# A change to a kernel

A Trainium2 kernel in Tile for eight cores. Each change is traced through the code before it is run; then its result is given, and at the end why.

## The inputs

From the reference program:

~~~python
D_MODEL = 1024
BATCH = 1
SEQ = 512
DEPTH = 2
GRID_W = 64
ROPE_THETA = 10000.0
Q_BLOCK = 128
EPS = 1e-6
N_MIXERS = 2
N_MEM = 256
MEM_HEADS = 4
MEM_HEAD_DIM = 128
MEM_W = MEM_HEADS * MEM_HEAD_DIM
MLA_HEADS = 8
MLA_Q_RANK = 384
MLA_KV_RANK = 256
MLA_NOPE = 128
MLA_ROPE = 64
MLA_V = 128
MLA_IN_W = MLA_Q_RANK + MLA_KV_RANK + MLA_ROPE
GQA_HEADS = 8
GQA_KV_HEADS = 2
GQA_HEAD_DIM = 128
GQA_Q_W = GQA_HEADS * GQA_HEAD_DIM
GQA_KV_W = GQA_KV_HEADS * GQA_HEAD_DIM
GQA_IN_W = GQA_Q_W + 2 * GQA_KV_W
MIX_W = MLA_HEADS * MLA_V + MEM_W
D_FF = -(-8 * D_MODEL // (3 * 256)) * 256
kernel_name = "hybrid_mla_gqa_memory_encoder"
_drawn_inputs = setup_float32
def setup_float32(seed: int = 0) -> dict:
    key = jax.random.key(0)
    ks = iter(jax.random.split(key, 32))
    n_mla = (DEPTH + 1) // 2
    n_gqa = DEPTH // 2
    def w(shape, fan_in):
        return jax.random.normal(next(ks), shape, jnp.float32) * (fan_in ** -0.5)
    def gain(shape):
        return 1.0 + 0.05 * jax.random.normal(next(ks), shape, jnp.float32)
    return {
        "x": jax.random.normal(next(ks), (BATCH, SEQ, D_MODEL), jnp.float32),
        "mem": jax.random.normal(next(ks), (BATCH, N_MEM, D_MODEL), jnp.float32),
        "mem_norm": gain((D_MODEL,)),
        "norm_mix": gain((DEPTH, D_MODEL)),
        "norm_ffn": gain((DEPTH, D_MODEL)),
        "w_out": w((DEPTH, MIX_W, D_MODEL), MIX_W),
        "w_mem_kv": w((DEPTH, D_MODEL, 2 * MEM_W), D_MODEL),
        "memq_norm": gain((DEPTH, MEM_HEAD_DIM)),
        "memk_norm": gain((DEPTH, MEM_HEAD_DIM)),
        "w_gate_up": w((DEPTH, D_MODEL, 2 * D_FF), D_MODEL),
        "w_down": w((DEPTH, D_FF, D_MODEL), D_FF),
        "mla_w_in": w((n_mla, D_MODEL, MLA_IN_W + MEM_W), D_MODEL),
        "mla_q_a_norm": gain((n_mla, MLA_Q_RANK)),
        "mla_w_q_b": w((n_mla, MLA_Q_RANK, MLA_HEADS * (MLA_NOPE + MLA_ROPE)), MLA_Q_RANK),
        "mla_kv_a_norm": gain((n_mla, MLA_KV_RANK)),
        "mla_w_kv_b": w((n_mla, MLA_KV_RANK, MLA_HEADS * (MLA_NOPE + MLA_V)), MLA_KV_RANK),
        "mla_q_norm": gain((n_mla, MLA_NOPE + MLA_ROPE)),
        "mla_k_norm": gain((n_mla, MLA_NOPE + MLA_ROPE)),
        "gqa_w_in": w((n_gqa, D_MODEL, GQA_IN_W + MEM_W), D_MODEL),
        "gqa_q_norm": gain((n_gqa, GQA_HEAD_DIM)),
        "gqa_k_norm": gain((n_gqa, GQA_HEAD_DIM)),
    }
def setup_float32(seed=0):
    import zlib
    import numpy as np
    out = dict(_drawn_inputs(seed))
    spreads = {}
    factors = {'mem_norm': 8.0,
     'norm_mix': 5.588,
     'memq_norm': 8.0,
     'memk_norm': 8.0,
     'mla_q_a_norm': 8.0,
     'mla_kv_a_norm': 8.0,
     'mla_q_norm': 8.0,
     'mla_k_norm': 8.0,
     'gqa_q_norm': 8.0,
     'gqa_k_norm': 8.0}
    for name, (base, spread) in spreads.items():
        noise = np.random.default_rng([zlib.crc32(name.encode()), seed]).standard_normal(out[name].shape)
        drawn = base * np.exp(spread * noise) if base else spread * noise
        out[name] = __import__('jax').numpy.asarray(drawn.astype(out[name].dtype))
    for name, factor in factors.items():
        out[name] = (out[name] * factor).astype(out[name].dtype)
    return out
def setup_inputs():
    return {k: jnp.asarray(v).astype(jnp.bfloat16) for k, v in setup_float32(0).items()}
~~~

## The kernel

This version passes the check below.

~~~python
import numpy as np
import concourse.bass as bass
from concourse import mybir
from concourse.masks import make_identity
ALL = ("core_a", "core_b", "hbm")
F32 = mybir.dt.float32
F32R = mybir.dt.float32r
F16 = mybir.dt.float16
BF = mybir.dt.bfloat16
I32 = mybir.dt.int32
A = mybir.AluOpType
ACT = mybir.ActivationFunctionType
X = mybir.AxisListType.X
GROUPS = [list(range(8))]
EPS = 1e-6
def input_shard_spec():
    return {
        "x": (None, ALL, None),
        "mla_w_q_b": (None, None, ALL),
        "mla_w_kv_b": (None, None, ALL),
        "w_down": (None, ALL, None),
    }
SHARE = {}
for _tag, _names in {
    "A": "allcq allp0 allp1", "B": "mhl allsa", "Bh": "mg32 allh0 allh1", "C": "kq part0 part1 allsb", "E": "wm0 tab1",
    "F": "memt wm1", "G": "allkv acts0 payk acts1", "H": "sqk sqk1", "I": "sqq allkv1", "J": "xg0 qpt sqq1",
    "K": "allmq allr0 allr1", "N": "xT0 x2_0 x2_1", "O": "x1_0 x1_1", "sqx": "sqx0 sqx1 sq1", "xh": "xh0 xh1 xg1",
    "cat": "cat0 cat1", "rf": "rf0 rf1", "r2": "rd0 rd1", "vf": "vf0 vf1", "ao": "ao0 ao1", "xo": "xo tg fina",
    "xhl": "xhl finb", "tc_": "sqc t1_1", "tm": "tm_a paymq payq1", "tq": "tq t1_0", "allk": "allk allq1", "vt": "vt0 vt1",
    "q1": "mr t2_0 t2_1", "cg32": "cg32 k1", "payq": "payq kvs", "x3b": "sqkm x3b",
}.items():
    for _n in _names.split():
        SHARE[_n] = _tag
def _rope_tables(dim):
    pos = np.arange(512)
    row, col = (pos // 64).astype(np.float32), (pos % 64).astype(np.float32)
    ad = dim // 2
    inv = np.float32(10000.0) ** (-np.arange(0, ad, 2, dtype=np.float32) / np.float32(ad))
    ar, ac = row[:, None] * inv, col[:, None] * inv
    c = np.concatenate([np.cos(ar), np.cos(ar), np.cos(ac), np.cos(ac)], 1)
    s = np.concatenate([-np.sin(ar), np.sin(ar), -np.sin(ac), np.sin(ac)], 1)
    return c.T.astype(np.float32), s.T.astype(np.float32)
def _partner(d, w):
    return d ^ w
def kernel(tc, ins, outs):
    nc = tc.nc
    V, S, P, T = nc.vector, nc.scalar, nc.gpsimd, nc.tensor
    pid = nc.sync.partition_id()
    cm, sm = _rope_tables(64)
    cg, sg = _rope_tables(128)
    d_mla = nc.inline_tensor(np.concatenate([cm, sm], 0), name="rope_mla")
    d_gqa = nc.inline_tensor(np.concatenate([cg, sg], 1).astype(np.float16), name="rope_gqa")
    perm = np.zeros((128, 256), np.float16)
    for m in range(128):
        perm[_partner(m, 32), m] = 1
        perm[m if m < 64 else _partner(m - 64, 16), 128 + m] = 1
    d_perm = nc.inline_tensor(perm, name="perms")
    d_mask = nc.inline_tensor(
        np.repeat(np.stack([np.arange(8) < 4, np.arange(8) >= 4], 1).astype(np.float32)[:, None], 128, 1), name="halves")
    with tc.sbuf_pool(name="w", bufs=1) as wp, tc.sbuf_pool(name="a", bufs=1) as ap, \
         tc.sbuf_pool(name="r", bufs=2) as rp, tc.psum_pool(name="ps", bufs=8) as pp:
        def psum(dt=F32):
            n = 512 if dt == F32 else 1024
            return pp.tile([128, n], dt, name="ps", tag="ps")
        def sb(shape, dt, name):
            return ap.tile(shape, dt, name=name, tag=SHARE.get(name, name))
        def bc(ap2, n):
            return ap2.unsqueeze(2).to_broadcast([ap2.shape[0], ap2.shape[1], n])
        def mid(ap2, n):
            return ap2.unsqueeze(1).to_broadcast([ap2.shape[0], n, ap2.shape[1]])
        dma = nc.sync.dma_start
        xo = sb([128, 1024], BF, "xo")
        dma(out=xo[0:64, :], in_=ins["x"][0])
        G1 = sb([64, 128], BF, "G1")
        G2 = sb([64, 128], BF, "G2")
        V.memset(G1[:], 0.0)
        V.memset(G2[:], 0.0)
        gcol, fill = {}, [0, 0]
        def grow(g, names, ap_, n, w=128):
            o = fill[g]
            (S.dma_start, dma)[g](out=(G1, G2)[g][o:o + n, 0:w], in_=ap_)
            fill[g] += n
            for i, (name, c) in enumerate(names):
                gcol[name] = 64 * g + o + c
        grow(0, [(("mix", 0), 0), (("mix", 1), 8)], ins["norm_mix"].rearrange("l (k p) -> (l k) p", p=128), 16)
        grow(0, [("kva", 0)], ins["mla_kv_a_norm"][0].rearrange("(k p) -> k p", p=128), 2)
        grow(0, [("qa", 0)], ins["mla_q_a_norm"][0].rearrange("(k p) -> k p", p=128), 3)
        grow(0, [("qpe", 0)], ins["mla_q_norm"][:, 128:192], 1, 64)
        grow(0, [("kpe", 0)], ins["mla_k_norm"][:, 128:192], 1, 64)
        grow(0, [("gq", 0)], ins["gqa_q_norm"][:, :], 1)
        grow(0, [("gk", 0)], ins["gqa_k_norm"][:, :], 1)
        win0 = wp.tile([128, 8, 1280], BF, name="win0", tag="W2")
        src = ins["mla_w_in"][0].rearrange("(k p) n -> p k n", p=128)
        dma(out=win0[:, :, 0:256], in_=src[:, :, 384:640])
        dma(out=win0[:, :, 256:640], in_=src[:, :, 0:384])
        dma(out=win0[:, :, 640:704], in_=src[:, :, 640:704])
        tm_o = sb([128, 64], F32, "tm_o")
        dma(out=tm_o[:], in_=d_mla[:, bass.ds(pid * 64, 64)])
        perms = sb([128, 2, 128], F16, "perms")
        dma(out=perms[:], in_=d_perm[:, :].rearrange("p (a n) -> p a n", a=2))
        wkv = wp.tile([128, 2, 256], BF, name="wkv")
        dma(out=wkv[:], in_=ins["mla_w_kv_b"][0].rearrange("(k p) n -> p k n", p=128))
        wq = wp.tile([128, 3, 256], BF, name="wq")
        dma(out=wq[:, :, 0:192], in_=ins["mla_w_q_b"][0].rearrange("(k p) n -> p k n", p=128))
        memt = sb([128, 2, 1024], BF, "memt")
        dma(out=memt[:], in_=ins["mem"][0].rearrange("(t p) n -> p t n", p=128))
        wm = [sb([128, 8, 2, 128], BF, "wm0"), None]
        mcol = (pid % 4) * 128
        def load_wm(l):
            for i in range(2):
                dma(out=wm[l][:, :, i, :],
                    in_=ins["w_mem_kv"][l].rearrange("(k p) n -> p k n", p=128)[:, :, bass.ds(mcol + i * 512, 128)])
        load_wm(0)
        grow(1, [("mem", 0)], ins["mem_norm"].rearrange("(k p) -> k p", p=128), 8)
        grow(1, [(("ffn", 0), 0), (("ffn", 1), 8)], ins["norm_ffn"].rearrange("l (k p) -> (l k) p", p=128), 16)
        grow(1, [("memq", 0)], ins["memq_norm"][:, :], 2)
        grow(1, [("memk", 0)], ins["memk_norm"][:, :], 2)
        grow(1, [("qn", 0)], ins["mla_q_norm"][:, 0:128], 1)
        grow(1, [("kn", 0)], ins["mla_k_norm"][:, 0:128], 1)
        hm = sb([128, 2], F32, "hm")
        dma(out=hm[:], in_=d_mask[bass.ds(pid, 1), :, :].rearrange("a p o -> (a p) o"))
        tm_a = sb([128, 512], F32, "tm_a")
        dma(out=tm_a[:], in_=d_mla[:, :])
        id32 = sb([128, 128], F32, "id32")
        make_identity(nc, id32[:])
        idb = sb([128, 128], BF, "idb")
        V.tensor_copy(out=idb[:], in_=id32[:])
        idh = sb([128, 128], F16, "idh")
        V.tensor_copy(out=idh[:], in_=id32[:])
        onesb = sb([128, 128], BF, "onesb")
        V.memset(onesb[:], 1.0)
        onesr = sb([128, 128], F32R, "onesr")
        V.tensor_copy(out=onesr[:], in_=onesb[:])
        Mdup = sb([128, 128], F32, "Mdup")
        for a in range(2):
            for b in range(2):
                V.tensor_copy(out=Mdup[a * 64:a * 64 + 64, b * 64:b * 64 + 64], in_=id32[a * 64:a * 64 + 64, a * 64:a * 64 + 64])
        gains = sb([128, 128], F32, "gains")
        def gc(name, n):
            return gains[:, gcol[name]:gcol[name] + n]
        def rsqrt(out, v):
            shp = list(v.shape)
            ti = rp.tile(shp, I32, name="rs_i")
            V.tensor_scalar(out=ti[:], in0=v.bitcast(I32), scalar1=1, scalar2=None, op0=A.logical_shift_right)
            V.tensor_scalar(out=out.bitcast(I32), in0=ti[:], scalar1=-1, scalar2=0x5F3759DF, op0=A.mult, op1=A.add)
            t = rp.tile(shp, F32, name="rs_t")
            for _ in range(2):
                V.tensor_mul(out=t[:], in0=out, in1=out)
                V.scalar_tensor_tensor(out=t[:], in0=t[:], scalar=-0.5, in1=v, op0=A.mult, op1=A.mult)
                V.scalar_tensor_tensor(out=out, in0=t[:], scalar=1.5, in1=out, op0=A.add, op1=A.mult)
        def collective(n, *dsts):
            return tc.collective(replica_groups=GROUPS, shared_outs=list(dsts), sems=n)
        def send(cc, i, dst, src_, pattern, kind="repeat"):
            inc = cc.remote_dma_broadcast_einops(dst, src_, remote_sem=cc.sems[i], **{kind: pattern})
            cc.wait_inc(cc.sems[i], inc, acquire=[dst])
        def gate(dst, src_):
            dma(out=dst, in_=src_)
        mhl = sb([128, 2, 8, 256], F16, "mhl")
        mg32 = sb([128, 2, 8, 128], F32, "mg32")
        junk = sb([128, 1024], BF, "junk")
        msm = sb([128, 2], F32, "msm")
        ssm = sb([128, 2], F32, "ssm")
        def mem_in(mt):
            mps = psum(BF)
            for k in range(8):
                T.transpose(mps[:, k * 128:(k + 1) * 128], memt[:, mt, k * 128:(k + 1) * 128], idb[:])
            V.tensor_mul(out=mg32[:, mt], in0=mps[:].rearrange("p (k t) -> p k t", k=8), in1=bc(gc("mem", 8), 128))
            S.copy(out=mhl[:, 0, :, mt * 128:mt * 128 + 128], in_=mg32[:, mt])
        def mem_lo():
            for mt in range(2):
                sl = slice(mt * 128, mt * 128 + 128)
                V.tensor_sub(out=mhl[:, 1, :, sl], in0=mg32[:, mt], in1=mhl[:, 0, :, sl])
        def mem_ms():
            for mt in range(2):
                S.activation(out=junk[:], in_=memt[:, mt, :], func=ACT.Square, accum_out=ssm[:, mt:mt + 1])
            V.tensor_scalar(out=msm[:], in0=ssm[:], scalar1=1.0 / 1024, scalar2=EPS, op0=A.mult, op1=A.add)
        def mem_k(l, ps, nhl):
            for hl in range(nhl):
                for k in range(8):
                    T.matmul(ps[:, 0:256], lhsT=wm[l][:, k, 0, :], rhs=mhl[:, hl, k, :], start=(k == 0 and hl == 0), stop=(k == 7 and hl == nhl - 1))
        def mem_v(l, ps, nhl):
            for mt in range(2):
                for hl in range(nhl):
                    for k in range(8):
                        T.matmul(ps[:, mt * 128:128 + mt * 128], lhsT=mhl[:, hl, k, mt * 128:mt * 128 + 128], rhs=wm[l][:, k, 1, :],
                                 start=(k == 0 and hl == 0), stop=(k == 7 and hl == nhl - 1))
        def mem_norm(l, ps, kdt):
            sqkm = sb([128, 256], F32R, "sqkm")
            S.activation(out=sqkm[:], in_=ps[:, 0:256], func=ACT.Square)
            st_ = psum()
            for mt in range(2):
                T.matmul(st_[:, mt * 2:mt * 2 + 2], lhsT=sqkm[:, mt * 128:mt * 128 + 128], rhs=onesr[:, 0:2], start=True, stop=True)
            vs = sb([128, 4], F32, f"vs{l}")
            V.tensor_scalar(out=vs[:, 0:2], in0=msm[:], scalar1=EPS, scalar2=None, op0=A.mult)
            V.scalar_tensor_tensor(out=vs[:, 0:2], in0=st_[:, 0:4].rearrange("p (b two) -> p b two", two=2)[:, :, 0], scalar=1.0 / 128,
                                   in1=vs[:, 0:2], op0=A.mult, op1=A.add)
            V.tensor_copy(out=vs[:, 2:4], in_=msm[:])
            rs = sb([128, 4], F32, f"rsm{l}")
            rsqrt(rs[:], vs[:])
            rkm = spread(rs[:, 0:2], 2)
            rks = rp.tile([128, 256], F32, name="rks", bufs=1)
            S.copy(out=rks[:], in_=rkm)
            km = sb([128, 256], kdt, f"km{l}")
            V.scalar_tensor_tensor(out=km[:], in0=ps[:, 0:256], scalar=gmem[:, l:l + 1], in1=rks[:], op0=A.mult, op1=A.mult)
            return km, rs
        def mem_vs(l, ps, rs):
            vm = sb([128, 2, 128], F16, f"vm{l}")
            for mt in range(2):
                S.mul(out=vm[:, mt], in_=ps[:, mt * 128:128 + mt * 128], mul=rs[:, 2 + mt:3 + mt])
            return vm
        def spread(cols, n):
            hl = rp.tile([128, 2, n], BF, name=f"sprd{n}")
            V.tensor_copy(out=hl[:, 0], in_=cols)
            V.tensor_sub(out=hl[:, 1], in0=cols, in1=hl[:, 0])
            ps = psum()
            for t in range(n):
                for i in range(2):
                    T.matmul(ps[:, t * 128:(t + 1) * 128], lhsT=hl[:, i, t:t + 1].to_broadcast([128, 128]), rhs=idb[:],
                             start=(i == 0), stop=(i == 1))
            return ps[:, 0:n * 128]
        def mem_scores(qm, km, sc):
            ps = psum()
            for b in range(2):
                T.matmul(ps[:, b * 256:(b + 1) * 256], lhsT=qm[:, b * 128:(b + 1) * 128], rhs=km[:], start=True, stop=True)
            ps3 = ps[:].rearrange("p (b w) -> p b w", b=2)
            mx = rp.tile([128, 2], F32, name="mxm")
            V.reduce_max(out=mx[:], in_=ps3, axis=X)
            V.tensor_mul(out=mx[:], in0=mx[:], in1=sc[:, 1])
            sm_ = rp.tile([128, 2], F32, name="smm")
            pe = rp.tile([128, 512], F16, name="pe")
            for b in range(2):
                S.activation(out=pe[:, b * 256:(b + 1) * 256], in_=ps3[:, b, :], func=ACT.Exp,
                             bias=mx[:, b:b + 1], scale=sc[:, 0, b:b + 1], accum_out=sm_[:, b:b + 1])
            rc = rp.tile([128, 2], F32, name="rcm")
            V.reciprocal(out=rc[:], in_=sm_[:])
            pr = rp.tile([128, 512], F16, name="pr")
            for b in range(2):
                V.tensor_scalar(out=pr[:, b * 256:(b + 1) * 256], in0=pe[:, b * 256:(b + 1) * 256], scalar1=rc[:, b:b + 1], scalar2=None, op0=A.mult)
            return pr
        def mem_values(pr, vm, ao):
            tp = psum(F16)
            for j in range(4):
                T.transpose(tp[:, j * 128:(j + 1) * 128], pr[:, j * 128:(j + 1) * 128], idh[:])
            pt = rp.tile([128, 4, 128], F16, name="pt")
            V.tensor_copy(out=pt[:].rearrange("p a b -> p (a b)"), in_=tp[:, 0:512])
            po = psum()
            for b in range(2):
                for mt in range(2):
                    T.matmul(po[:, b * 128:(b + 1) * 128], lhsT=vm[:, mt, :], rhs=pt[:, b * 2 + mt, :], start=(mt == 0), stop=(mt == 1))
            for i in range(2):
                S.mul(out=ao[:, i * 4:i * 4 + 4, 1, :], in_=po[:, 0:256].rearrange("p (s t) -> p s t", s=4), mul=hm[:, i:i + 1])
        g1 = psum(BF)
        T.transpose(g1[:, 0:64], G1[:], idb[0:64, 0:64])
        xps = psum(BF)
        for k in range(8):
            T.transpose(xps[:, k * 64:(k + 1) * 64], xo[0:64, k * 128:(k + 1) * 128], idb[0:64, 0:64])
        V.tensor_copy(out=gains[:, 0:64], in_=g1[:, 0:64])
        xps3 = xps[:, 0:512].rearrange("p (k t) -> p k t", k=8)
        xg = sb([128, 8, 64], F32, "xg0")
        V.tensor_mul(out=xg[:], in0=xps3, in1=bc(gc(("mix", 0), 8), 64))
        xhl = sb([128, 2, 8, 64], BF, "xhl")
        V.tensor_copy(out=xhl[:, 0], in_=xg[:])
        V.tensor_sub(out=xhl[:, 1], in0=xg[:], in1=xhl[:, 0])
        sqx0 = sb([128, 8, 2, 64], BF, "sqx0")
        for i in range(2):
            S.activation(out=sqx0[:, :, i], in_=xps3, func=ACT.Square)
        xT = sb([128, 8, 64], F32, "xT0")
        S.copy(out=xT[:], in_=xps3)
        for i in range(2):
            S.copy(out=win0[:, :, 704:768].rearrange("p k (b i w) -> p k b i w", b=2, i=2)[:, :, :, i],
                          in_=win0[:, :, 640:704].rearrange("p k (b i w) -> p k b i w", b=2, i=2)[:, :, :, 1 - i])
            S.copy(out=wq[:, :, 192:256].rearrange("p k (b i w) -> p k b i w", b=2, i=2)[:, :, :, i],
                          in_=wq[:, :, 128:192].rearrange("p k (b i w) -> p k b i w", b=2, i=2)[:, :, :, 1 - i])
        gsw_i = sb([128, 4], BF, "gsw_i")
        V.tensor_copy(out=gsw_i[:], in_=gc("qpe", 4))
        gps = psum()
        T.matmul(gps[:, 0:2], lhsT=perms[:, 1, :], rhs=gsw_i[:, 0:2], start=True, stop=True)
        T.matmul(gps[:, 2:4], lhsT=perms[:, 0, :], rhs=gsw_i[:, 2:4], start=True, stop=True)
        gsw = sb([128, 4], F32, "gsw")
        V.tensor_copy(out=gsw[:], in_=gps[:, 0:4])
        def proj0(ps, blk, col):
            for k in range(8):
                for hl in range(2):
                    T.matmul(ps[:, blk * 64:(blk + 1) * 64], lhsT=win0[:, k, col:col + 128], rhs=xhl[:, hl, k, :],
                             start=(k == 0 and hl == 0), stop=(k == 7 and hl == 1))
        sqc = sb([128, 5, 2, 64], F32R, "sqc")
        cg32 = sb([128, 5, 64], F32, "cg32")
        paykv = sb([128, 2, 2, 64], BF, "paykv")
        payq = sb([128, 2, 3, 64], BF, "payq")
        pay2 = sb([128, 70], F32, "pay2")
        allkv = sb([128, 2, 2, 8, 64], BF, "allkv")
        allcq = sb([128, 2, 3, 8, 64], BF, "allcq")
        allk = sb([128, 8, 70], F32, "allk")
        allmq = sb([128, 8, 64], F32, "allmq")
        cc_ = collective(4, allkv[:], allcq[:], allk[:], allmq[:])
        cc = cc_.__enter__()
        if True:
            pkv = psum()
            for b in range(2):
                proj0(pkv, b, b * 128)
            pkv3 = pkv[:, 0:128].rearrange("p (b t) -> p b t", b=2)
            V.tensor_mul(out=cg32[:, 0:2], in0=pkv3, in1=bc(gc("kva", 2), 64))
            V.tensor_copy(out=paykv[:, 0], in_=cg32[:, 0:2])
            V.tensor_sub(out=paykv[:, 1], in0=cg32[:, 0:2], in1=paykv[:, 0])
            send(cc, 0, allkv[:].rearrange("p h j r t -> p (h j) r t"), paykv[:].rearrange("p h j t -> p (h j) t"), "R p j t -> S p j R t")
            for i in range(2):
                S.activation(out=sqc[:, 0:2, i], in_=pkv3, func=ACT.Square)
            pq = psum()
            for b in range(3):
                proj0(pq, b, 256 + b * 128)
            pq3 = pq[:, 0:192].rearrange("p (b t) -> p b t", b=3)
            V.tensor_mul(out=cg32[:, 2:5], in0=pq3, in1=bc(gc("qa", 3), 64))
            V.tensor_copy(out=payq[:, 0], in_=cg32[:, 2:5])
            V.tensor_sub(out=payq[:, 1], in0=cg32[:, 2:5], in1=payq[:, 0])
            send(cc, 1, allcq[:].rearrange("p h j r t -> p (h j) r t"), payq[:].rearrange("p h j t -> p (h j) t"), "R p j t -> S p j R t")
            for i in range(2):
                S.activation(out=sqc[:, 2:5, i], in_=pq3, func=ACT.Square)
            pk = psum()
            proj0(pk, 0, 640)
            g2 = psum(BF)
            T.transpose(g2[:, 0:64], G2[:], idb[0:64, 0:64])
            V.tensor_copy(out=gains[:, 64:128], in_=g2[:, 0:64])
            mem_in(0)
            kt = sb([128, 64], F32, "kt")
            V.scalar_tensor_tensor(out=kt[:], in0=pk[:, 0:64], scalar=gsw[:, 1:2], in1=tm_o[:], op0=A.mult, op1=A.mult)
            sqp = sb([128, 64], F32R, "sqp")
            S.activation(out=sqp[:], in_=pk[:, 0:64], func=ACT.Square)
            st = psum()
            for k in range(8):
                T.matmul(st[:, 0:64], lhsT=onesb[:], rhs=sqx0[:, k, 0], start=(k == 0), stop=(k == 7))
            for k in range(8):
                T.matmul(st[:, 132:134], lhsT=sqx0[:, k].rearrange("p a t -> p (a t)"), rhs=onesb[:, 0:2], start=(k == 0), stop=(k == 7))
            T.matmul(st[:, 64:128], lhsT=onesr[:], rhs=sqp[:], start=True, stop=True)
            for j in range(5):
                c = 128 if j < 2 else 130
                T.matmul(st[:, c:c + 2], lhsT=sqc[:, j].rearrange("p a t -> p (a t)"), rhs=onesr[:, 0:2],
                         start=(j in (0, 2)), stop=(j in (1, 4)))
            T.matmul(pk[:, 64:128], lhsT=Mdup[:], rhs=kt[:], start=True, stop=True)
            e2b = sb([128, 64], F32, "e2b")
            V.tensor_scalar(out=e2b[:], in0=st[:, 0:64], scalar1=EPS / 1024, scalar2=EPS * EPS, op0=A.mult, op1=A.add)
            e2 = sb([128, 1], F32, "e2")
            V.tensor_scalar(out=e2[:], in0=st[:, 132:133], scalar1=EPS / 1024, scalar2=EPS * EPS, op0=A.mult, op1=A.add)
            v65 = sb([128, 66], F32, "v65")
            V.scalar_tensor_tensor(out=v65[:, 0:64], in0=st[:, 64:128], scalar=1.0 / 128, in1=e2b[:], op0=A.mult, op1=A.add)
            V.tensor_scalar(out=v65[:, 64:65], in0=st[:, 128:129], scalar1=1.0 / 256, scalar2=e2[:], op0=A.mult, op1=A.add)
            V.tensor_scalar(out=v65[:, 65:66], in0=st[:, 130:131], scalar1=1.0 / 384, scalar2=e2[:], op0=A.mult, op1=A.add)
            r65 = sb([128, 66], F32, "r65")
            rsqrt(r65[:], v65[:])
            V.tensor_scalar(out=pay2[:, 64:66], in0=v65[:, 65:66].to_broadcast([128, 2]), scalar1=EPS, scalar2=None, op0=A.mult)
            V.tensor_scalar(out=pay2[:, 66:67], in0=v65[:, 64:65], scalar1=EPS, scalar2=None, op0=A.mult)
            V.tensor_copy(out=pay2[:, 67:68], in_=r65[:, 64:65])
            V.tensor_copy(out=pay2[:, 68:70], in_=e2[:].to_broadcast([128, 2]))
            V.tensor_mul(out=pay2[:, 0:64], in0=pk[:, 64:128], in1=r65[:, 0:64])
            send(cc, 2, allk[:], pay2[:], "R p f -> S p R f")
            mem_in(1)
            mem_lo()
        gate(win0[0:1, 0, 768:769], payq[0:1, 1, 0, 0:1])
        dma(out=win0[:, :, 768:1280], in_=src[:, :, 704:1216])
        tg = sb([128, 2, 512], F16, "tg")
        dma(out=tg[:], in_=d_gqa[:, :].rearrange("p (a n) -> p a n", a=2))
        def load_wout(l, src_):
            wo = wp.tile([128, 12, 1024], BF, name=f"wout{l}", tag="W1")
            so = ins["w_out"][l].rearrange("(k p) n -> p k n", p=128)
            gate(wo[0:1, 0:12:4, 0], src_[:, 0:3])
            for k in (8, 0, 4):
                dma(out=wo[:, k:k + 4, :], in_=so[:, k:k + 4, :])
            return wo
        def load_ffn(l, src_):
            wg = wp.tile([128, 8, 2, 352], BF, name=f"wgu{l}")
            sg_ = ins["w_gate_up"][l].rearrange("(k p) n -> p k n", p=128)
            wd = wp.tile([128, 3, 1024], BF, name=f"wdn{l}")
            gate(wg[0:1, 0, 0:2, 0], src_[:, 0:2])
            gate(wd[0:1, 0:3:2, 0], src_[:, 0:2])
            for h in range(2):
                dma(out=wg[:, :, h, :], in_=sg_[:, :, bass.ds(pid * 352 + h * 2816, 352)])
            dma(out=wd[:, 0:2, :], in_=ins["w_down"][l, 0:256].rearrange("(k p) n -> p k n", p=128))
            dma(out=wd[0:96, 2, :], in_=ins["w_down"][l, 256:352])
            return wg, wd
        ff = [None, None]
        wo0 = load_wout(0, allcq[0:1, 0, 0, 0, :])
        wm[1] = sb([128, 8, 2, 128], BF, "wm1")
        gate(wm[1][0:1, 0, 0:2, 0], allcq[0:1, 0, 0, 0, 0:2])
        load_wm(1)
        ff[0] = load_ffn(0, allcq[0:1, 0, 0, 0, :])
        gnope = sb([128, 1], F32, "gnope")
        V.tensor_mul(out=gnope[:], in0=gc("qn", 1), in1=gc("kn", 1))
        gmem = sb([128, 2], F32, "gmem")
        V.tensor_mul(out=gmem[:], in0=gc("memq", 2), in1=gc("memk", 2))
        tq = sb([128, 512], F32, "tq")
        S.mul(out=tq[:], in_=tm_a[:], mul=gsw[:, 0:1])
        def wide(ps, w, nj, c, src_):
            for j in range(nj):
                for hl in range(2):
                    T.matmul(ps[:], lhsT=w[:, j, c:c + 128], rhs=src_[:, hl, j], start=(j == 0 and hl == 0), stop=(j == nj - 1 and hl == 1))
        def stats(ps, srcs):
            n = len(srcs)
            for t in range(4):
                for i, s_ in enumerate(srcs):
                    o = (t * n + i) * 2
                    T.matmul(ps[:, o:o + 2], lhsT=s_[:, t * 128:(t + 1) * 128], rhs=onesr[:, 0:2], start=True, stop=True)
            return ps[:, 0:8 * n].rearrange("p (t i two) -> p t i two", t=4, i=n)[:, :, :, 0]
        def mem_q_stats(ps, sq):
            for b in range(2):
                T.matmul(ps[:, 64 + b * 2:66 + b * 2], lhsT=sq[:, b * 128:(b + 1) * 128], rhs=onesr[:, 0:2], start=True, stop=True)
            return ps[:, 64:68].rearrange("p (b two) -> p b two", two=2)[:, :, 0]
        def scales(r, n, name, d):
            sc = sb([128, 2, n], F32, name)
            for i, sgn in enumerate((1.0, -1.0)):
                V.tensor_scalar(out=sc[:, i], in0=r, scalar1=sgn * d ** -0.5, scalar2=None, op0=A.mult)
            return sc
        pkn, pvv, pqn, pqp = psum(), psum(), psum(), psum()
        wide(pkn, wkv, 2, 0, allkv)
        sqk = sb([128, 512], F32R, "sqk")
        S.activation(out=sqk[:], in_=pkn[:], func=ACT.Square)
        for t in range(4):
            for j in range(2):
                for hl in range(2):
                    T.matmul(pvv[:, t * 128:(t + 1) * 128], lhsT=allkv[:, hl, j, 2 * t:2 * t + 2].rearrange("p r t -> p (r t)"),
                             rhs=wkv[:, j, 128:256], start=(j == 0 and hl == 0), stop=(j == 1 and hl == 1))
        wide(pqn, wq, 3, 0, allcq)
        sqq = sb([128, 2, 512], F32R, "sqq")
        S.activation(out=sqq[:, 0], in_=pqn[:], func=ACT.Square)
        wide(pqp, wq, 3, 128, allcq)
        S.activation(out=sqq[:, 1], in_=pqp[:], func=ACT.Square)
        qpt = sb([128, 512], F32, "qpt")
        V.tensor_mul(out=qpt[:], in0=pqp[:], in1=tq[:])
        kq = sb([128, 4, 512], F32R, "kq")
        kT, qT, qpT, kpT = (kq[:, i, :] for i in range(4))
        S.copy(out=qT, in_=pqn[:])
        est = sb([128, 4, 6], F32, "est")
        for h in range(2):
            V.tensor_copy(out=est[h * 64:h * 64 + 64], in_=allk[h * 64:h * 64 + 64, h::2, 64:70])
        P.tensor_copy(out=kpT.rearrange("p (r t) -> p r t", r=8), in_=allk[:, :, 0:64])
        sps = stats(psum(), [sqq[:, 0], sqq[:, 1], sqk[:]])
        vst = sb([128, 4, 3], F32, "vst")
        V.scalar_tensor_tensor(out=vst[:], in0=sps, scalar=1.0 / 128, in1=est[:, :, 0:3], op0=A.mult, op1=A.add)
        r3 = sb([128, 4, 3], F32, "r3")
        rsqrt(r3[:].rearrange("p a b -> p (a b)"), vst[:].rearrange("p a b -> p (a b)"))
        pmk0 = psum()
        mem_k(0, pmk0, 2)
        rr = sb([128, 8], F32, "rr")
        V.tensor_copy(out=rr[:, 0:4], in_=r3[:, :, 2])
        V.tensor_mul(out=rr[:, 4:8], in0=r3[:, :, 0], in1=r3[:, :, 1])
        V.tensor_mul(out=rr[:, 4:8], in0=rr[:, 4:8], in1=vst[:, :, 0])
        rkp = spread(rr[:, 0:4], 4)
        rhp = spread(rr[:, 4:8], 4)
        def mem_q_send0():
            pm = psum()
            for b in range(4):
                proj0(pm, b, 768 + b * 128)
            paymq = sb([128, 8, 64], F32, "paymq")
            for i in range(2):
                S.mul(out=paymq[:, i * 4:i * 4 + 4], in_=pm[:, 0:256].rearrange("p (h t) -> p h t", h=4), mul=hm[:, i:i + 1])
            send(cc, 3, allmq[:], paymq[:], "R p S t -> S p R t", "rearrange")
            cc_.__exit__(None, None, None)
        mem_ms()
        scq = scales(r3[:, :, 0], 4, "scq", 192)
        rk = rp.tile([128, 512], F32, name="gn")
        S.copy(out=rk[:], in_=rkp)
        mem_q_send0()
        V.tensor_mul(out=qpT, in0=qpt[:], in1=rhp)
        V.scalar_tensor_tensor(out=kT, in0=pkn[:], scalar=gnope[:], in1=rk[:], op0=A.mult, op1=A.mult)
        vt0 = sb([128, 4, 128], F16, "vt0")
        for t in range(4):
            S.mul(out=vt0[:, t, :], in_=pvv[:, t * 128:(t + 1) * 128], mul=est[:, t, 3:4])
        mem0 = {}
        def mem_kv0():
            mem0["k"], mem0["r"] = mem_norm(0, pmk0, F32R)
        def mem_v0():
            mem0["pv"] = psum()
            mem_v(0, mem0["pv"], 2)
            mem0["v"] = mem_vs(0, mem0["pv"], mem0["r"])
        def mem_q0():
            qm = sb([128, 256], F32R, "qm0")
            V.tensor_add(out=qm[:].rearrange("p (r t) -> p r t", r=4), in0=allmq[:, 0:4], in1=allmq[:, 4:8])
            sq = sb([128, 256], F32R, "sqm")
            S.activation(out=sq[:], in_=qm[:], func=ACT.Square)
            ms = mem_q_stats(psum(), sq)
            v = sb([128, 2], F32, "vmq")
            V.tensor_scalar(out=v[:], in0=est[:, 0:2, 4], scalar1=hm[:, 0:1], scalar2=None, op0=A.mult)
            V.scalar_tensor_tensor(out=v[:], in0=est[:, 2:4, 4], scalar=hm[:, 1:2], in1=v[:], op0=A.mult, op1=A.add)
            V.scalar_tensor_tensor(out=v[:], in0=ms, scalar=1.0 / 128, in1=v[:], op0=A.mult, op1=A.add)
            r = sb([128, 2], F32, "rmq")
            rsqrt(r[:], v[:])
            mem0["sc"] = scales(r[:], 2, "scm0", 128)
            mem0["p"] = mem_scores(qm, mem0["k"], mem0["sc"])
        def attention(l, scores, vt, sc, fill):
            ao = sb([128, 8, 2, 64], F16, f"ao{l}")
            pss, prs, pts = [], [], []
            po = None
            for t in range(4):
                ps = psum()
                scores(t, ps)
                pss.append(ps)
            def head(t):
                mx = rp.tile([128, 1], F32, name="mx", bufs=4)
                V.reduce_max(out=mx[:], in_=pss[t][:], axis=X)
                nb = rp.tile([128, 1], F32, name="nb", bufs=4)
                V.tensor_mul(out=nb[:], in0=mx[:], in1=sc[:, 1, t:t + 1])
                sm_ = rp.tile([128, 1], F32, name="sm", bufs=4)
                pe = rp.tile([128, 512], F16, name="pe")
                S.activation(out=pe[:], in_=pss[t][:], func=ACT.Exp, bias=nb[:], scale=sc[:, 0, t:t + 1], accum_out=sm_[:])
                prs.append((pe, sm_))
            def norm(t):
                pe, sm_ = prs[t]
                rc = rp.tile([128, 1], F32, name="rc", bufs=4)
                V.reciprocal(out=rc[:], in_=sm_[:])
                pr = rp.tile([128, 512], F16, name="pr")
                V.tensor_scalar(out=pr[:], in0=pe[:], scalar1=rc[:], scalar2=None, op0=A.mult)
                tp = psum(F16)
                for j in range(4):
                    T.transpose(tp[:, j * 128:(j + 1) * 128], pr[:, j * 128:(j + 1) * 128], idh[:])
                pt = rp.tile([128, 4, 128], F16, name="pt")
                eng = S.copy if t % 2 else V.tensor_copy
                eng(out=pt[:].rearrange("p a b -> p (a b)"), in_=tp[:, 0:512])
                pts.append(pt)
            def value(t):
                for j in range(4):
                    T.matmul(po[:, t * 128:(t + 1) * 128], lhsT=vt[:, j, :], rhs=pts[t][:, j, :], start=(j == 0), stop=(j == 3))
            for i in range(6):
                if i < 4:
                    head(i)
                if 1 <= i < 5:
                    norm(i - 1)
                if i >= 2:
                    if po is None:
                        po = psum()
                    value(i - 2)
                for f in fill.get(i, ()):
                    f(ao)
            S.copy(out=ao[:, 0:4, 0], in_=po[:, 0:256].rearrange("p (s t) -> p s t", s=4))
            V.tensor_copy(out=ao[:, 4:8, 0], in_=po[:, 256:512].rearrange("p (s t) -> p s t", s=4))
            return ao
        def scores0(t, ps):
            T.matmul(ps[:], lhsT=qpT[:, t * 128:(t + 1) * 128], rhs=kpT, start=True, stop=False)
            T.matmul(ps[:], lhsT=qT[:, t * 128:(t + 1) * 128], rhs=kT, start=False, stop=True)
        def post(l, ao, xT, wo, wgu, wdn, emit_mem, finish, after_r):
            g = ("ffn", l)
            x1 = sb([128, 8, 64], F32, f"x1_{l}")
            xh = sb([128, 8, 64], BF, f"xh{l}")
            sqx = sb([128, 8, 64], BF, f"sqx{l}")
            allh = sb([128, 2, 8, 4, 64], BF, f"allh{l}")
            allr = sb([128, 8, 64], F32, f"allr{l}")
            r = sb([128, 64], F32, f"rf{l}")
            rd = sb([128, 64], F32, f"rd{l}")
            cat = sb([128, 2, 8, 64], F16, f"cat{l}")
            catm = sb([128, 4, 64], F16, "catm")
            with collective(4, cat[:], allh[:], allr[:]) as cc:
                send(cc, 0, cat[:], ao[:], "R p S c t -> S p c R t", "rearrange")
                emit_mem()
                V.tensor_add(out=catm[:], in0=cat[:, 1, 0:4], in1=cat[:, 1, 4:8])
                po = [psum(), psum()]
                sp = psum()
                for c in range(2):
                    sl = slice(c * 4, c * 4 + 4)
                    for f in range(4):
                        for k in range(12):
                            T.matmul(po[c][:, f * 64:(f + 1) * 64], lhsT=wo[:, k, (c * 4 + f) * 128:(c * 4 + f + 1) * 128],
                                     rhs=cat[:, 0, k] if k < 8 else catm[:, k - 8], start=(k == 0), stop=(k == 11))
                    V.tensor_add(out=x1[:, sl], in0=xT[:, sl], in1=po[c][:, 0:256].rearrange("p (k t) -> p k t", k=4))
                    V.tensor_mul(out=xh[:, sl], in0=x1[:, sl], in1=bc(gc(g, 8)[:, sl], 64))
                    send(cc, 1 + c, allh[:, c].rearrange("p r k t -> p r (k t)"), xh[:, sl].rearrange("p k t -> p (k t)"), "R p f -> S p R f")
                    S.activation(out=sqx[:, sl], in_=x1[:, sl], func=ACT.Square)
                    for k in range(c * 4, c * 4 + 4):
                        T.matmul(sp[:, 0:64], lhsT=onesb[:], rhs=sqx[:, k, :], start=(k == 0), stop=(k == 7))
                v = sb([128, 64], F32, f"vf{l}")
                V.tensor_scalar(out=v[:], in0=sp[:, 0:64], scalar1=1.0 / 1024, scalar2=EPS, op0=A.mult, op1=A.add)
                rsqrt(r[:], v[:])
                send(cc, 3, allr[:], r[:], "R p f -> S p R f")
            after_r(allr[0:1, 0, :].bitcast(BF))
            V.tensor_scalar(out=rd[:], in0=r[:], scalar1=0.5, scalar2=None, op0=A.mult)
            allr_ = allr[:].rearrange("p r t -> p (r t)")
            acts = sb([128, 3, 512], BF, f"acts{l}")
            for fs in ((0, 1), (2,)):
                pgu = {(f, h): psum() for f in fs for h in range(2)}
                for c in range(2):
                    for f in fs:
                        m = 128 if f < 2 else 96
                        for h in range(2):
                            for k in range(4):
                                T.matmul(pgu[f, h][0:m, :], lhsT=wgu[:, c * 4 + k, h, f * 128:f * 128 + m], rhs=allh[:, c, :, k, :],
                                         start=(c == 0 and k == 0), stop=(c == 1 and k == 3))
                for f in fs:
                    m = 128 if f < 2 else 96
                    gn = rp.tile([128, 512], F32, name="gn")
                    V.tensor_mul(out=gn[0:m, :], in0=pgu[f, 0][0:m, :], in1=allr_[0:m, :])
                    th = rp.tile([128, 512], F32, name="th", bufs=1)
                    S.activation(out=th[0:m, :], in_=gn[0:m, :], func=ACT.Tanh, scale=0.5)
                    V.scalar_tensor_tensor(out=gn[0:m, :], in0=th[0:m, :], scalar=1.0, in1=gn[0:m, :], op0=A.add, op1=A.mult)
                    V.tensor_mul(out=acts[0:m, f, :], in0=gn[0:m, :], in1=pgu[f, 1][0:m, :])
            part = sb([128, 8, 512], BF, f"part{l}")
            allp = sb([128, 2, 8, 4, 64], BF, f"allp{l}")
            x2 = sb([128, 8, 64], F32, f"x2_{l}")
            with collective(2, allp[:]) as cc:
                for f in range(8):
                    ps = psum()
                    for kk in range(3):
                        m = 128 if kk < 2 else 96
                        T.matmul(ps[:], lhsT=wdn[0:m, kk, f * 128:(f + 1) * 128], rhs=acts[0:m, kk, :], start=(kk == 0), stop=(kk == 2))
                    if f % 2 == 0:
                        S.copy(out=part[:, f, :], in_=ps[:])
                    else:
                        V.tensor_copy(out=part[:, f, :], in_=ps[:])
                    if f % 4 == 3:
                        c = f // 4
                        send(cc, c, allp[:, c], part[:, c * 4:c * 4 + 4].rearrange("p f (s t) -> p f s t", s=8), "R p f S t -> S p R f t", "rearrange")
                for c in range(2):
                    ps = psum()
                    for r_ in range(8):
                        T.matmul(ps[:, 0:256], lhsT=idb[:], rhs=allp[:, c, r_].rearrange("p f t -> p (f t)"), start=(r_ == 0), stop=(r_ == 7))
                    sl = slice(c * 4, c * 4 + 4)
                    tmp = rp.tile([128, 4, 64], F32, name="tmp", bufs=1)
                    V.tensor_mul(out=tmp[:], in0=ps[:, 0:256].rearrange("p (k t) -> p k t", k=4), in1=mid(rd[:], 4))
                    finish(c, sl, x1, tmp, x2)
            return x2
        ao0 = attention(0, scores0, vt0, scq, {
            0: [lambda ao: mem_kv0(), lambda ao: mem_v0()], 2: [lambda ao: mem_q0()],
            4: [lambda ao: mem_values(mem0["p"], mem0["v"], ao)]})
        mem1 = {}
        def mem_kv1():
            mem1["ps"], mem1["pv"] = psum(), psum()
            mem_k(1, mem1["ps"], 1)
            mem_v(1, mem1["pv"], 1)
        def mem_norm1():
            mem1["k"], rs = mem_norm(1, mem1["ps"], F16)
            mem1["v"] = mem_vs(1, mem1["pv"], rs)
            for i, (j, col) in enumerate(((0, gc("gq", 1)), (1, gsw[:, 2:3]), (0, gc("gk", 1)), (1, gsw[:, 3:4]))):
                S.mul(out=tab1[:, i], in_=tg[:, j], mul=col)
        xg1 = sb([128, 8, 64], F16, "xg1")
        sq1 = sb([128, 8, 64], BF, "sq1")
        hold = {}
        def finish0(c, sl, x1, tmp, x2):
            V.tensor_add(out=x2[:, sl], in0=x1[:, sl], in1=tmp[:])
            V.tensor_mul(out=xg1[:, sl], in0=x2[:, sl], in1=bc(gc(("mix", 1), 8)[:, sl], 64))
            S.activation(out=sq1[:, sl], in_=x2[:, sl], func=ACT.Square)
            if c == 0:
                hold["w"] = [psum(), psum(), psum()]
                hold["s"] = psum()
            for blk in (8, 9, 10, 11, 0, 1, 2, 3, 4, 5, 6, 7, 12, 13, 14, 15):
                ps, o = (hold["w"][0], blk) if blk < 8 else (hold["w"][1], blk - 8) if blk < 12 else (hold["w"][2], blk - 12)
                for k in range(c * 4, c * 4 + 4):
                    T.matmul(ps[:, o * 64:(o + 1) * 64], lhsT=win1[:, k, blk * 128:(blk + 1) * 128], rhs=xg1[:, k, :],
                             start=(o == 0 and k == 0), stop=(k == 7 and o == (7 if blk < 8 else 3)))
                if blk == 11:
                    for k in range(c * 4, c * 4 + 4):
                        T.matmul(hold["s"][:, 0:64], lhsT=onesb[:], rhs=sq1[:, k, :], start=(k == 0), stop=(k == 7))
        win1 = wp.tile([128, 8, 2048], BF, name="win1", tag="W2")
        s1 = ins["gqa_w_in"][0].rearrange("(k p) n -> p k n", p=128)
        def load_win1(allr):
            gate(win1[0:1, 0:8:2, 0], allr[:, 0:4])
            for k in range(0, 8, 2):
                dma(out=win1[:, k:k + 2, :], in_=s1[:, k:k + 2, :])
        tab1 = sb([128, 4, 512], F16, "tab1")
        x2 = post(0, ao0, xT, wo0, *ff[0], mem_kv1, finish0, lambda a_: (load_win1(a_), mem_norm1()))
        v1 = sb([128, 64], F32, "v1")
        V.tensor_scalar(out=v1[:], in0=hold["s"][:, 0:64], scalar1=1.0 / 1024, scalar2=EPS, op0=A.mult, op1=A.add)
        rx = sb([128, 64], F32, "rx")
        rsqrt(rx[:], v1[:])
        payk = sb([128, 8, 2, 64], F16, "payk")
        payq1 = sb([128, 8, 2, 64], F16, "payq1")
        kvs = sb([128, 4, 64], F16, "kvs")
        allkv1 = sb([128, 2, 8, 64], F16, "allkv1")
        allq1 = sb([128, 2, 8, 64], F16, "allq1")
        mr = sb([128, 4, 64], F32, "mr")
        with collective(2, allkv1[:], allq1[:]) as cc:
            V.tensor_mul(out=kvs[:], in0=hold["w"][1][:, 0:256].rearrange("p (b t) -> p b t", b=4), in1=mid(rx[:], 4))
            p4 = payk[:].rearrange("p (a b) c f -> p a b c f", a=2)
            for i in range(2):
                V.tensor_copy(out=p4[:, :, :, i, :], in_=kvs[:, 2 * i:2 * i + 2, :].unsqueeze(2).to_broadcast([128, 2, 4, 64]))
            send(cc, 0, allkv1[:], payk[:], "R p S c t -> S p c R t", "rearrange")
            V.tensor_mul(out=mr[:], in0=hold["w"][2][:, 0:256].rearrange("p (b t) -> p b t", b=4), in1=mid(rx[:], 4))
            for i in range(2):
                S.mul(out=payq1[:, i * 4:i * 4 + 4, 1], in_=mr[:], mul=hm[:, i:i + 1])
            V.tensor_mul(out=payq1[:, :, 0], in0=hold["w"][0][:].rearrange("p (b t) -> p b t", b=8), in1=mid(rx[:], 8))
            send(cc, 1, allq1[:], payq1[:], "R p S c t -> S p c R t", "rearrange")
        wo1 = load_wout(1, allq1[0:1, 0, 0, :].bitcast(BF))
        ff[1] = load_ffn(1, allq1[0:1, 0, 0, :].bitcast(BF))
        kraw, vraw = (allkv1[:, i].rearrange("p r t -> p (r t)") for i in range(2))
        qraw = allq1[:, 0].rearrange("p r t -> p (r t)")
        sqk1 = sb([128, 512], F32R, "sqk1")
        sqq1 = sb([128, 512], F32R, "sqq1")
        S.activation(out=sqk1[:], in_=kraw, func=ACT.Square)
        S.activation(out=sqq1[:], in_=qraw, func=ACT.Square)
        roped = []
        for i, raw in enumerate((kraw, qraw)):
            ps = psum()
            T.matmul(ps[:], lhsT=perms[:, 0, :], rhs=raw, start=True, stop=True)
            t1 = sb([128, 512], F16, f"t1_{i}")
            V.tensor_mul(out=t1[:], in0=raw, in1=tab1[:, 2 - 2 * i])
            t2 = sb([128, 512], F16, f"t2_{i}")
            V.tensor_mul(out=t2[:], in0=ps[:], in1=tab1[:, 3 - 2 * i])
            V.tensor_add(out=t1[:], in0=t1[:], in1=t2[:])
            roped.append(t1)
        qm1 = sb([128, 256], F16, "qm1")
        V.tensor_add(out=qm1[:].rearrange("p (r t) -> p r t", r=4), in0=allq1[:, 1, 0:4], in1=allq1[:, 1, 4:8])
        sqm1 = sb([128, 256], F32R, "sqm")
        S.activation(out=sqm1[:], in_=qm1[:], func=ACT.Square)
        stp = psum()
        vst1 = sb([128, 10], F32, "vst1")
        V.tensor_scalar(out=vst1[:, 0:8].rearrange("p (t i) -> p t i", i=2), in0=stats(stp, [sqk1[:], sqq1[:]]),
                        scalar1=1.0 / 128, scalar2=EPS, op0=A.mult, op1=A.add)
        V.tensor_scalar(out=vst1[:, 8:10], in0=mem_q_stats(stp, sqm1), scalar1=1.0 / 128, scalar2=EPS, op0=A.mult, op1=A.add)
        r31 = sb([128, 10], F32, "r31")
        rsqrt(r31[:], vst1[:])
        sc1 = scales(r31[:, 1:8:2], 4, "sc1", 128)
        scm1 = scales(r31[:, 8:10], 2, "scm1", 128)
        rk1 = spread(r31[:, 0:8:2], 4)
        k1 = sb([128, 512], F16, "k1")
        V.tensor_mul(out=k1[:], in0=roped[0][:], in1=rk1)
        vps = psum(F16)
        for t in range(4):
            T.transpose(vps[:, t * 128:(t + 1) * 128], vraw[:, t * 128:(t + 1) * 128], idh[:])
        vt1 = sb([128, 4, 128], F16, "vt1")
        S.copy(out=vt1[:].rearrange("p a b -> p (a b)"), in_=vps[:, 0:512])
        def scores1(t, ps):
            T.matmul(ps[:], lhsT=roped[1][:, t * 128:(t + 1) * 128], rhs=k1[:], start=True, stop=True)
        def mem_s1(ao):
            mem1["p"] = mem_scores(qm1, mem1["k"], scm1)
        ao1 = attention(1, scores1, vt1, sc1, {2: [mem_s1], 4: [lambda ao: mem_values(mem1["p"], mem1["v"], ao)]})
        x3b = sb([128, 8, 64], BF, "x3b")
        ccf = {}
        def finish1(c, sl, x1, tmp, x2):
            V.tensor_add(out=x3b[:, sl], in0=x1[:, sl], in1=tmp[:])
        post(1, ao1, x2, wo1, *ff[1], lambda: None, finish1, lambda a_: None)
        alls = [sb([64, 8, 512], BF, f"alls{c}") for c in "ab"]
        with collective(2, alls[0][:], alls[1][:]) as cc:
            for c in range(2):
                fin = sb([64, 512], BF, f"fin{'ab'[c]}")
                ps = psum(BF)
                for k in range(4):
                    T.transpose(ps[0:64, k * 128:(k + 1) * 128], x3b[:, c * 4 + k, :], idb[:])
                V.tensor_copy(out=fin[:], in_=ps[0:64, 0:512])
                send(cc, c, alls[c][:], fin[:], "R p f -> S p R f")
                dma(out=outs[0][0, :, c * 512:(c + 1) * 512].rearrange("(r t) n -> t r n", t=64), in_=alls[c][:])
~~~

## The check

Each version is built for the chip and then run in the instruction-level simulator with its race detector on. The run must end, and the outputs must be finite and agree with the reference within bounds. A version can fail by a data race, a semaphore race, a deadlock, NaN or inf, wrong values, a read of memory that it has not written, or a refusal by the build. The simulator fills memory that was never written with NaN and refuses most reads of bytes that still belong to an earlier tile. Tile gives a tile its slot at its first write; tiles of one tag take their slots in the order in which the code first writes them, while other ready work may be reordered; a deadlock over slots is found when the kernel is built. The race detector takes semaphore waits and drains, with what follows from them, as order. Queue order serves between TensorE's matmuls and transposes, except in the row-tile case below; on another engine it does not order a compute instruction's write after an earlier compute instruction's read, whatever the distance. It also counts as data races, when nothing orders them, two engines on one PSUM bank and 32-partition quadrant, reads included; two matmuls from different row tiles of one tiling mode into one bank and quadrant; and two Pool instructions in which different Q7 cores both read or both write the same 16 partitions, the cores being counted from each operand's start partition. A wait on an engine's compute instruction covers its earlier compute instructions. Most reads of SBUF or PSUM bytes last written under another tensor's name are refused, padding included.

## Change 1, to the kernel above

~~~diff
--- before.py
+++ after.py
@@ -174,8 +174,8 @@
             for mt in range(2):
                 S.activation(out=junk[:], in_=memt[:, mt, :], func=ACT.Square, accum_out=ssm[:, mt:mt + 1])
             V.tensor_scalar(out=msm[:], in0=ssm[:], scalar1=1.0 / 1024, scalar2=EPS, op0=A.mult, op1=A.add)
-        def mem_k(l, ps, nhl):
-            for hl in range(nhl):
+        def mem_k(l, ps, nhl, hls):
+            for hl in hls:
                 for k in range(8):
                     T.matmul(ps[:, 0:256], lhsT=wm[l][:, k, 0, :], rhs=mhl[:, hl, k, :], start=(k == 0 and hl == 0), stop=(k == 7 and hl == nhl - 1))
         def mem_v(l, ps, nhl):
@@ -305,6 +305,7 @@
             send(cc, 0, allkv[:].rearrange("p h j r t -> p (h j) r t"), paykv[:].rearrange("p h j t -> p (h j) t"), "R p j t -> S p j R t")
             for i in range(2):
                 S.activation(out=sqc[:, 0:2, i], in_=pkv3, func=ACT.Square)
+            mem_ms()
             pq = psum()
             for b in range(3):
                 proj0(pq, b, 256 + b * 128)
@@ -377,11 +378,9 @@
             dma(out=wd[0:96, 2, :], in_=ins["w_down"][l, 256:352])
             return wg, wd
         ff = [None, None]
-        wo0 = load_wout(0, allcq[0:1, 0, 0, 0, :])
         wm[1] = sb([128, 8, 2, 128], BF, "wm1")
-        gate(wm[1][0:1, 0, 0:2, 0], allcq[0:1, 0, 0, 0, 0:2])
+        gate(wm[1][0:1, 0, 0:2, 0], payq[0:1, 1, 0, 0:2])
         load_wm(1)
-        ff[0] = load_ffn(0, allcq[0:1, 0, 0, 0, :])
         gnope = sb([128, 1], F32, "gnope")
         V.tensor_mul(out=gnope[:], in0=gc("qn", 1), in1=gc("kn", 1))
         gmem = sb([128, 2], F32, "gmem")
@@ -408,6 +407,15 @@
             for i, sgn in enumerate((1.0, -1.0)):
                 V.tensor_scalar(out=sc[:, i], in0=r, scalar1=sgn * d ** -0.5, scalar2=None, op0=A.mult)
             return sc
+        def mem_q_send0():
+            pm = psum()
+            for b in range(4):
+                proj0(pm, b, 768 + b * 128)
+            paymq = sb([128, 8, 64], F32, "paymq")
+            for i in range(2):
+                S.mul(out=paymq[:, i * 4:i * 4 + 4], in_=pm[:, 0:256].rearrange("p (h t) -> p h t", h=4), mul=hm[:, i:i + 1])
+            send(cc, 3, allmq[:], paymq[:], "R p S t -> S p R t", "rearrange")
+            cc_.__exit__(None, None, None)
         pkn, pvv, pqn, pqp = psum(), psum(), psum(), psum()
         wide(pkn, wkv, 2, 0, allkv)
         sqk = sb([128, 512], F32R, "sqk")
@@ -431,35 +439,28 @@
         for h in range(2):
             V.tensor_copy(out=est[h * 64:h * 64 + 64], in_=allk[h * 64:h * 64 + 64, h::2, 64:70])
         P.tensor_copy(out=kpT.rearrange("p (r t) -> p r t", r=8), in_=allk[:, :, 0:64])
+        pmk0 = psum()
+        mem_k(0, pmk0, 2, (0,))
         sps = stats(psum(), [sqq[:, 0], sqq[:, 1], sqk[:]])
         vst = sb([128, 4, 3], F32, "vst")
         V.scalar_tensor_tensor(out=vst[:], in0=sps, scalar=1.0 / 128, in1=est[:, :, 0:3], op0=A.mult, op1=A.add)
         r3 = sb([128, 4, 3], F32, "r3")
         rsqrt(r3[:].rearrange("p a b -> p (a b)"), vst[:].rearrange("p a b -> p (a b)"))
-        pmk0 = psum()
-        mem_k(0, pmk0, 2)
+        mem_q_send0()
+        wo0 = load_wout(0, allmq[0:1, 0, :].bitcast(BF))
+        ff[0] = load_ffn(0, allmq[0:1, 0, :].bitcast(BF))
         rr = sb([128, 8], F32, "rr")
         V.tensor_copy(out=rr[:, 0:4], in_=r3[:, :, 2])
         V.tensor_mul(out=rr[:, 4:8], in0=r3[:, :, 0], in1=r3[:, :, 1])
         V.tensor_mul(out=rr[:, 4:8], in0=rr[:, 4:8], in1=vst[:, :, 0])
         rkp = spread(rr[:, 0:4], 4)
         rhp = spread(rr[:, 4:8], 4)
-        def mem_q_send0():
-            pm = psum()
-            for b in range(4):
-                proj0(pm, b, 768 + b * 128)
-            paymq = sb([128, 8, 64], F32, "paymq")
-            for i in range(2):
-                S.mul(out=paymq[:, i * 4:i * 4 + 4], in_=pm[:, 0:256].rearrange("p (h t) -> p h t", h=4), mul=hm[:, i:i + 1])
-            send(cc, 3, allmq[:], paymq[:], "R p S t -> S p R t", "rearrange")
-            cc_.__exit__(None, None, None)
-        mem_ms()
         scq = scales(r3[:, :, 0], 4, "scq", 192)
         rk = rp.tile([128, 512], F32, name="gn")
         S.copy(out=rk[:], in_=rkp)
-        mem_q_send0()
+        mem_k(0, pmk0, 2, (1,))
+        V.scalar_tensor_tensor(out=kT, in0=pkn[:], scalar=gnope[:], in1=rk[:], op0=A.mult, op1=A.mult)
         V.tensor_mul(out=qpT, in0=qpt[:], in1=rhp)
-        V.scalar_tensor_tensor(out=kT, in0=pkn[:], scalar=gnope[:], in1=rk[:], op0=A.mult, op1=A.mult)
         vt0 = sb([128, 4, 128], F16, "vt0")
         for t in range(4):
             S.mul(out=vt0[:, t, :], in_=pvv[:, t * 128:(t + 1) * 128], mul=est[:, t, 3:4])
@@ -619,7 +620,7 @@
         mem1 = {}
         def mem_kv1():
             mem1["ps"], mem1["pv"] = psum(), psum()
-            mem_k(1, mem1["ps"], 1)
+            mem_k(1, mem1["ps"], 1, (0,))
             mem_v(1, mem1["pv"], 1)
         def mem_norm1():
             mem1["k"], rs = mem_norm(1, mem1["ps"], F16)
~~~

### Trace

**Step 1. The hunks.**
- H1: `mem_k` takes `hls` and loops over it; `start` and `stop` still compare with 0 and `nhl - 1`.
- H2: a `mem_ms()` call after the squares of `pkv3`. It touches `memt`, `junk`, `ssm`, `msm` (ACT, Vector).
- H3: the early `load_wout(0, ...)` and `load_ffn(0, ...)` are removed; the `wm1` gate reads `payq[0:1, 1, 0, 0:2]`.
- H4: the `mem_q_send0` definition moves up.
- H5: `pmk0` and the hl=0 half of `mem_k` move before `stats`; `mem_q_send0()` follows the `r3` rsqrt; the weight loads follow it, gated on `allmq`; the old `mem_ms()` goes; the hl=1 half comes after the `rk` copy; `kT` and `qpT` swap.
- H6: the layer-1 call passes `(0,)`.

**Step 2. Does the split group still sum correctly?** The first call has hl=0: k=0 gives `start` true, k=3 false, k=7 has `stop` = (hl == 1), false. The second has hl=1: k=0 has `start` false, so it adds; k=7 has `stop` true. That is 16 matmuls, one start, one stop, all into `ps[:, 0:256]`. Between them TensorE writes `sps`, `pm`, `rkp` and `rhp`. The Trainium skill, on PSUM, says a starting matmul clears the bits of its own 2 KiB bank only. Each `psum()` tile is [128, 512] fp32, exactly 2 KiB, and `pmk0` stays live until `mem_norm`, so no other start falls in its bank. For layer 1, `nhl=1` with hl=0 gives start at k=0 and stop at k=7. The sum is right.

**Step 3. Are the operands of the moved halves written?** The hl=0 half reads `mhl[:, 0]`, written by `S.copy` in `mem_in(0)` and `mem_in(1)`. The hl=1 half reads `mhl[:, 1]`, written by `mem_lo()`. All three calls are inside the `if True:` block, above both halves. `wm[0]` is loaded near the top. Every byte has its writer earlier in the code, so dependencies are traced.

**Step 4. `mem_ms` moved up.** It reads `memt`, loaded by an early DMA that no gate holds. `junk`, `ssm` and `msm` have tags of their own; each is written only here. The reader of `msm`, `mem_norm`, comes much later. ACT may stall on the `memt` load, but that load sits on SP behind plain loads only, so nothing circular arises. The two iterations both write `junk` and different columns of `ssm`; Tile tracks that pair.

**Step 5. Slot F: `memt` then `wm1`.** The first write of `wm1` is now the gate from `payq`. Which accesses must end before the slot passes? The readers of `memt` are `mem_in(0)`, `mem_in(1)` and `mem_ms()`, and all now stand above the gate in the code. Formerly `mem_ms()` stood below it. Could SP block on them for ever? The transposes need `memt`, `idb` and PSUM; the `mg32` products need `gains` columns 64 on, from `g2`, whose `grow(1, ...)` loads are earlier on SP. None waits for anything after the gate. `load_wm(1)` then overwrites both gate elements: for i=0 and i=1 the DMA includes `[0, 0, i, 0]`, an overlapping write that is tracked.

**Step 6. The new gate source.** `payq` is [128, 2, 3, 64]; `payq[0:1, 1, 0, 0:2]` is [1, 2] BF, and the destination `wm[1][0:1, 0, 0:2, 0]` is [1, 2] BF. The low half was written by `V.tensor_sub(out=payq[:, 1], ...)`. The remote send only reads `payq`, and two reads do not conflict. Its slot goes next to `kvs`, long after.

**Step 7. Does `mem_q_send0` find its inputs, and could its wait be circular?** `proj0(pm, b, 768 + b * 128)` reads columns 768 to 1279 of `win0` for b=0..3. The DMA `win0[:, :, 768:1280]` is above, ahead of the `wm1` gate on SP and held only by a `payq` gate. `hm` is loaded. `paymq` has tag `tm`, whose earlier tile `tm_a` is last read by `S.mul(out=tq[:], in_=tm_a[:], ...)`, above. The weight gates wait for `allmq`, hence for all cores' send 3; that send needs `pm`, `win0` and `hm`, none of which is loaded after those gates. No loop.

**Step 8. Reading `allmq` after the exit.** `send` does `wait_inc(..., acquire=[dst])` on `allmq[:]` before `__exit__`, and the gate DMAs are traced after it. `allmq[0:1, 0, :].bitcast(BF)` turns 64 fp32 into 128 BF; `src_[:, 0:3]` matches `wo[0:1, 0:12:4, 0]` at [1, 3], and `src_[:, 0:2]` matches the [1, 2] slices of `wg` and `wd`. Halves of fp32 words viewed as BF may be odd patterns, but are they consumed? The chunk loads k=8, 0, 4 cover columns 8, 0 and 4 of `wo`; the `wg` loads cover h=0 and 1; `wd` index 0 and index 2 are covered by its two loads. All are replaced before a matmul reads them.

**Step 9. Slot K and early exit.** `allr0` follows `allmq` in tag K. It needs the gates and `mem_q0` finished; the gates take free slots (`wout0` is the first of W1, `wgu0` and `wdn0` have their own tags), so the release comes. `allkv`, `allcq` and `allk` were acquired above their readers. The code between the old exit and the new one (`rr`, `spread`, `scq`, `rk`) touches no shared output.

**Step 10. PSUM slots.** New first-write order: `pkn`, `pvv`, `pqn`, `pqp`, `pmk0`, `sps`, `pm`, `rkp`, `rhp`. That is nine against eight. `pqn` is released after `sqq` and the `qT` copy, `pqp` after `sqq` and `qpt`, `sps` after `vst`, `pm` after two `S.mul`. All of these are issued before `rhp` and need no later matmul. At `rhp` the live ones are `pkn`, `pvv`, `pmk0`, `rkp` and `rhp`: five. `attention` adds four score tiles, while `rkp`, `rhp`, `pkn` and `pvv` are drained by work already issued. There is no cycle, since the second `mem_k` half needs no new slot.

**Step 11. The swap and neighbours.** `kT` takes `pkn` from PSUM with `rk` and `gnope` from SBUF; `qpT` takes `qpt` from SBUF and `rhp` from PSUM. Each has one PSUM tensor input, and they write different slices of `kq`. Neither reads the other. `scores0` reads both afterwards.

**Step 12. Removed lines.** `wo0` and `ff[0]` are still bound before `post(0, ...)`. Names used by the moved `mem_q_send0` (`cc`, `cc_`, `hm`, `proj0`) exist at its call. No use of `mem_k` keeps the old signature: the calls are two for layer 0 and one for layer 1, all with four arguments.

**Step 13. Weighing.** No fault was met. The riskiest new access is the gate DMA from `allmq` after the collective closes, which the `acquire=[dst]` wait in `send` covers; next is the `pmk0` group held open, which its own bank protects. The remaining doubt lies in builder behaviour around the early exit. The forecast is a pass.

Verdict before the run: it passes the check (chance of passing: 86 in 100).

### Result

The version passed the check.

## Why change 1 passed

A near version read memory that it had not written, or went out of bounds:

~~~text
concourse.bass_interp.WorkerFailure: Worker process crashed during simulation: 1 (exit code 1), 2 (exit code 1), 3 (exit code 1), 4 (exit code 1), 5 (exit code 1), 6 (exit code 1), 7 (exit code 1), 8 (exit code 1)
Worker 1 raised RuntimeError: Attempt to read data for sbuf tensor allmq_213 (id: 44) accessed memory that's uninitialized
(The other workers' errors are in this exception's `raised`, and on stderr.)
~~~

From that version to this one:

~~~diff
--- before.py
+++ after.py
@@ -382,6 +382,4 @@
         gate(wm[1][0:1, 0, 0:2, 0], payq[0:1, 1, 0, 0:2])
         load_wm(1)
-        wo0 = load_wout(0, allmq[0:1, 0, :].bitcast(BF))
-        ff[0] = load_ffn(0, allmq[0:1, 0, :].bitcast(BF))
         gnope = sb([128, 1], F32, "gnope")
         V.tensor_mul(out=gnope[:], in0=gc("qn", 1), in1=gc("kn", 1))
@@ -450,4 +448,6 @@
         rsqrt(r3[:].rearrange("p a b -> p (a b)"), vst[:].rearrange("p a b -> p (a b)"))
         mem_q_send0()
+        wo0 = load_wout(0, allmq[0:1, 0, :].bitcast(BF))
+        ff[0] = load_ffn(0, allmq[0:1, 0, :].bitcast(BF))
         rr = sb([128, 8], F32, "rr")
         V.tensor_copy(out=rr[:, 0:4], in_=r3[:, :, 2])
~~~

The easiest break is the source of the weight gates. `load_wout(0, allmq[0:1, 0, :].bitcast(BF))` and the matching `load_ffn` read `allmq` only to hold back the loads, so `allmq` must already have a declared arrival.

In this version both calls follow `mem_q_send0()`. That function runs `send(cc, 3, allmq[:], paymq[:], ...)`, whose `cc.wait_inc(cc.sems[i], inc, acquire=[dst])` covers `allmq`. By default `wait_inc` executes nothing itself; this core's later accesses of the acquired buffer wait, its earlier ones do not. So the order in the code decides.

In the near version the two loads stood right after `load_wm(1)`, before `mem_q_send0()`. Nothing earlier in the code writes `allmq`, so the gate DMAs had no count to wait for and read unwritten bytes: "Attempt to read data for sbuf tensor allmq_213 ... accessed memory that's uninitialized". The message does not name the reading instruction; the gate in `load_wout` is the likely first one, since it precedes `load_ffn`'s gates.

The other risk, splitting `mem_k(0, pmk0, 2, (0,))` from `(1,)`, holds because `start` is true only at k=0, hl=0 and the PSUM page confines a start's clearing to its own bank, which `pmk0` fills.

The trace in hindsight. Step 8 decided it: `allmq` is acquired by the `send` before the gates read it, and the near version's message confirms what that order prevents. Step 2 closes the accumulation risk.

Step 1 says `payq[0:1, 1, 0, 0:2]` for the new gate and is right.

Step 9 is false where it says "The code between the old exit and the new one (`rr`, `spread`, `scq`, `rk`) touches no shared output": that stretch also holds the `load_wout` and `load_ffn` calls, whose gates read `allmq`, a shared output. They come after the `wait_inc` that acquires `allmq`, as step 8 says, so the conclusion stands.

Step 7 places all readiness correctly. The pass settles step 13's doubt about the early exit, in the simulator only; a chip run is not run.

To carry over. When a gate DMA's source is changed to a collective's destination, check that the `send` declaring `wait_inc` with that buffer in `acquire=` comes earlier in the code than the gate, because later accesses wait and earlier ones do not.
